# A change to a kernel

A Trainium2 kernel in Tile. Each change is traced through the code before it is run; then its result is given, and at the end why.

## The inputs

From the reference program:

~~~python
D_MODEL = 1024
BATCH = 1
SEQ = 256
DEPTH = 2
HEAD_DIM = 128
MOBA_HEADS = 4
RET_HEADS = 4
MOBA_BLOCK = 256
MOBA_TOPK = 3
MOBA_QCHUNK = 32
RET_CHUNK = 128
CONV_WIDTH = 3
PEER_HEADS = 8
PEER_NKEYS = 128
PEER_NEXPERTS = PEER_NKEYS * PEER_NKEYS
PEER_TOPK = 16
PEER_DKEY = 256
PEER_TOKCHUNK = 128
ROPE_THETA = 10000.0
EPS = 1e-6
N_EVEN = (DEPTH + 1) // 2
N_ODD = DEPTH // 2
MOBA_W = MOBA_HEADS * HEAD_DIM
RET_W = RET_HEADS * HEAD_DIM
EVEN_SPLITS = (MOBA_W, MOBA_W, MOBA_W, RET_W, RET_W, RET_W, RET_W)
EVEN_IN = sum(EVEN_SPLITS)
EVEN_OUT_IN = MOBA_W + RET_W
kernel_name = "moba_retention_shortconv_peer_hybrid"
_drawn_inputs = setup_inputs
def setup_inputs(seed: int = 0) -> dict:
    key = jax.random.key(seed)
    ks = jax.random.split(key, 16)
    f32 = jnp.float32
    nrm = lambda k, shape, sc: jax.random.normal(k, shape, f32) * sc
    return {
        "x": nrm(ks[0], (BATCH, SEQ, D_MODEL), 1.0),
        "norm_mix": 1.0 + nrm(ks[1], (DEPTH, D_MODEL), 0.02),
        "norm_ffn": 1.0 + nrm(ks[2], (DEPTH, D_MODEL), 0.02),
        "even_w_in": nrm(ks[3], (N_EVEN, D_MODEL, EVEN_IN), D_MODEL ** -0.5),
        "even_w_out": nrm(ks[4], (N_EVEN, EVEN_OUT_IN, D_MODEL), EVEN_OUT_IN ** -0.5),
        "odd_w_in": nrm(ks[5], (N_ODD, D_MODEL, 3 * D_MODEL), D_MODEL ** -0.5),
        "odd_conv": nrm(ks[6], (N_ODD, CONV_WIDTH, D_MODEL), CONV_WIDTH ** -0.5),
        "odd_w_out": nrm(ks[7], (N_ODD, D_MODEL, D_MODEL), D_MODEL ** -0.5),
        "peer_w_q": nrm(ks[8], (DEPTH, D_MODEL, PEER_HEADS * PEER_DKEY), D_MODEL ** -0.5),
        "peer_sub_keys": nrm(ks[9], (DEPTH, PEER_HEADS, 2, PEER_NKEYS, PEER_DKEY // 2), (PEER_DKEY // 2) ** -0.5),
        "peer_u": nrm(ks[10], (DEPTH, PEER_NEXPERTS, D_MODEL), D_MODEL ** -0.5),
        "peer_v": nrm(ks[11], (DEPTH, PEER_NEXPERTS, D_MODEL), 0.1),
        "final_norm": 1.0 + nrm(ks[12], (D_MODEL,), 0.02),
    }
def setup_inputs(seed=0):
    import zlib
    import numpy as np
    out = dict(_drawn_inputs(seed))
    spreads = {}
    factors = {'norm_ffn': 5.115, 'final_norm': 2.886}
    for name, (base, spread) in spreads.items():
        noise = np.random.default_rng([zlib.crc32(name.encode()), seed]).standard_normal(out[name].shape)
        drawn = base * np.exp(spread * noise) if base else spread * noise
        out[name] = __import__('jax').numpy.asarray(drawn.astype(out[name].dtype))
    for name, factor in factors.items():
        out[name] = (out[name] * factor).astype(out[name].dtype)
    return out
~~~

## The kernel

This version passes the check below. Parts that the changes do not touch are left out, as marked.

~~~python
from contextlib import ExitStack
import numpy as np
import concourse.bass as bass
import concourse.tile as tile
from concourse import mybir
from concourse._compat import with_exitstack
F32 = mybir.dt.float32
F32R = mybir.dt.float32r
BF16 = mybir.dt.bfloat16
U32 = mybir.dt.uint32
AF = mybir.ActivationFunctionType
OP = mybir.AluOpType
AX = mybir.AxisListType
PSUM = bass.MemoryType.PSUM
P = 128
S = 256
D = 1024
ND = D // P
EPS = 1e-6
HD = 128
SCALE = HD ** -0.5
NH = 4
PH = 8
NK = 128
TK = 16
NPAIR = 2 * PH
NEG = -3.0e38
WIDTHS = [TK // (a + 1) for a in range(TK)]
STARTS = [sum(WIDTHS[:a]) for a in range(TK)]
NC = sum(WIDTHS)
TG = 96
TD = S - TG
STEPS = TG
SUB = 32
RAW = 8
ROWS = 2
# ... lines 37 to 49 stand in the diff
C_ST = C_IO + P
C_DS = C_ST + TK
C_IB = C_DS + TK
C_ONE = C_IB + TK
C_N = C_ONE + 1
M_COS = 0
M_SIN = M_COS + 2 * HD
M_MASK = M_SIN + 2 * HD
M_DEC = M_MASK + 3 * P
M_N = M_DEC + NH * 3 * P
def shape_constants():
    c = np.zeros((P, C_N), np.float32)
    c[:, C_ID:C_ID + P] = np.eye(P)
    c[:, C_IO:C_IO + P] = np.arange(P)[None, :]
    c[:, C_ONE] = 1.0
    c[:, C_ST:C_ST + TK] = np.array(STARTS)[None, :]
# ... lines 66 to 75 left out
    for th in range(2):
# ... lines 77 to 92 left out
class Stream:
    SPLIT = 2
    def __init__(self, ctx, tc, srcs):
        self.nc = tc.nc
        self.srcs = srcs
        self.raw_pool = ctx.enter_context(tc.tile_pool(name="wraw", bufs=RAW))
        self.hi_pool = ctx.enter_context(tc.tile_pool(name="whi", bufs=3))
# ... lines 100 to 102 left out
        self.raw = {}
        self.part = {}
# ... lines 105 to 110 left out
        t = self.raw_pool.tile([P, D], F32, tag="raw", name=f"raw{i}")
        src = self.srcs[i]
        (self.nc.scalar if len(src) > 2 and src[2] else self.nc.sync).dma_start(t, src[0])
        self.raw[i] = t
    def whole(self, i):
        return self.srcs[i][1] is None
    def _split(self):
# ... lines 118 to 121 left out
        t = self.raw.pop(i)
        pools = self.more if i < self.end and i % 5 > 2 else (self.hi_pool, self.lo_pool)
        hi = pools[0].tile([P, D], F32R, tag="hi", name=f"hi{i}")
        lo = pools[1].tile([P, D], BF16, tag="lo", name=f"lo{i}")
        self.nc.scalar.copy(hi, t)
        eng = self.nc.gpsimd if self.srcs[i][1] else self.nc.vector
        eng.tensor_tensor(lo, t, hi.bitcast(F32), OP.subtract)
        self.part[i] = (hi, lo)
# ... lines 130 to 136 left out
    def ahead(self, extra=0):
        n = len(self.srcs)
        while True:
            if self.nl < n and self.free(self.nl - RAW):
                self._load()
            elif self.ns < min(n, self.nu + extra + self.depth()) and self.ns < self.nl:
                self._split()
            else:
                return
    def next(self, ahead=True):
        if ahead:
            self.ahead(1)
        i = self.nu
        self.nu += 1
        if self.whole(i):
            self.ns = max(self.ns, i + 1)
            return self.raw.pop(i)
        return self.part.pop(i)
@with_exitstack
def trunk_kernel(ctx, tc, x, small, cst, mcst, ew_in, ew_out, ow_in, ow_out, wq, keys, pu, pv, pun, gains, out):
# ... lines 157 to 161 left out
    pers = ctx.enter_context(tc.tile_pool(name="pers", bufs=1))
    ps_acc = ctx.enter_context(tc.tile_pool(name="ps_acc", bufs=1, space=PSUM))
# ... lines 164 to 171 left out
    def peer_srcs(l):
        r = [(wq[l, f], f not in (1, 2)) for f in range(NPAIR)]
        r += [(pu[l, i], None) for i in range(NK) if i not in PRE]
        r += [(pv[l, i], None, i % 2 == 1) for i in range(NK)]
        return r
    srcs += peer_srcs(0)
    OF = [b * ND + k for k in range(ND) for b in (1, 2, 0)]
    srcs += [(ow_in[f], i not in (1, 2) and i % 4 != 3) for i, f in enumerate(OF)]
    srcs += [(ow_out[c], c % 2 == 0 and c < 6) for c in range(ND)]
    srcs += peer_srcs(1)
    h = pers.tile([P, 2, D], F32, tag="h", name="h")
    C = pers.tile([P, C_N], F32, tag="cst", name="cst")
    G = pers.tile([P, 7 * ND], F32, tag="small", name="small")
    KO = pers.tile([P, NPAIR * NK], F32, tag="ko", name="ko")
    ident = C[:, C_ID:C_ID + P]
    iota = C[:, C_IO:C_IO + P]
    Xb = pers.tile([P, ND, S], BF16, tag="xb", name="xb")
    XF = pers.tile([P, ND, TD], F32, tag="xf", name="xf")
    XG = pers.tile([P, 2, D], F32, tag="xg", name="xg")
    IG = pers.tile([P, 2, TG], F32, tag="ig", name="ig")
    xv = {}
    st = Stream(ctx, tc, srcs)
    def hid_tile(name):
        return ps_hid.tile([P, 512], F32, tag="hid", name=name)
    def side_tile(name):
        return ps_side.tile([P, 512], F32, tag="side", name=name)
    def acc_tile(n, name):
        return ps_acc.tile([P, 512], F32, tag=f"acc{n}", name=name)
    uid = [0]
# ... lines 201 to 225 stand in the diff
        t = slice(th * P, (th + 1) * P)
        c = slice(col * 512, (col + 1) * 512)
        return [
            lambda: pe.matmul(acc, ah[:, t], hi[:, c], start=first, stop=False),
# ... lines 230 to 236 stand in the diff
            w = st.next()
            p = part(i)
            for a in range(4):
                run(v_mm(w, p, accs[a], a // 2, a % 2, i == 0, False))
        each(n - 2)
        each(n - 1)
        ws = [st.next(), st.next(ahead=False)]
        ps = [part(n - 2), part(n - 1)]
# ... lines 245 to 253 stand in the diff
        t = pool.tile([P, n], F32, tag="rs_t", name=nm("t"))
        v.tensor_scalar(ms, ssq, 1.0 / dim, EPS, op0=OP.mult, op1=OP.add)
        act.activation(t, ms, AF.Sqrt)
        v.reciprocal(y, t)
        v.tensor_tensor(t, y, y, OP.mult)
        v.tensor_tensor(t, t, ms, OP.mult)
        v.tensor_scalar(t, t, -0.5, 1.5, op0=OP.mult, op1=OP.add)
        v.tensor_tensor(y, y, t, OP.mult)
        return y
    Z = pers.tile([P, S], BF16, tag="z", name="z")
    def busy(n):
        ps = hid_tile(nm("busy"))
        for _ in range(n):
            pe.matmul(ps[:, :S], Z[:, :P], Z, start=True, stop=True)
    def new_x2():
        xv["x2"] = pers.tile([P, ND, 2, S], F32R, tag="x2", name=nm("x2"))
    class Sums:
        def __init__(self):
            self.w = pers.tile([P, 2, 8], F32, tag="nw", name=nm("nw"))
        def table(self):
            act.activation(self.w[:, 0, 6:7], C[:, C_ONE:C_ONE + 1], AF.Sqrt)
        def square(self, a, junk):
            th, ch = a // 2, a % 2
            act.activation(junk, h[:, th, ch * 512:(ch + 1) * 512], AF.Square, accum_out=self.w[:, th, ch:ch + 1])
        def col(self, th, i):
            return self.w[:, th, i:i + 1]
        def scale(self, th):
            return self.col(th, 7)
        def mean0(self, th):
            v.tensor_scalar(self.col(th, 2), self.col(th, 0), 1.0 / D, EPS, op0=OP.mult, op1=OP.add)
        def root(self, th):
            act.activation(self.col(th, 3), self.col(th, 1), AF.Sqrt, scale=1.0 / D, bias=self.col(th, 2))
        def rstd(self, th):
            w = [self.col(th, i) for i in range(8)]
            v.scalar_tensor_tensor(w[5], w[1], 1.0 / D, w[2], op0=OP.mult, op1=OP.add)
            v.reciprocal(w[4], w[3])
            v.scalar_tensor_tensor(w[6], w[4], w[5], w[4], op0=OP.mult, op1=OP.mult)
            v.tensor_scalar(w[6], w[6], -0.5, 1.5, op0=OP.mult, op1=OP.add)
            v.tensor_tensor(w[7], w[4], w[6], OP.mult)
    class Norm(Sums):
# ... lines 294 to 301 stand in the diff
            self.table()
        def turn(self, a):
            th, ch = a // 2, a % 2
            if th == 0:
                for j in range(2):
# ... lines 307 to 319 stand in the diff
                                       op0=OP.mult, op1=OP.subtract)
                if k % 2:
                    gp.tensor_copy(Xb[:, kk - 1:kk + 1, :], x2[:, kk - 1:kk + 1, 0, :].bitcast(F32))
        def done(self, a, junk):
            if a == 1:
                self.turn(0)
            if a < 3:
                self.square(a, junk)
            if a == 1:
                self.mean0(0)
                self.root(0)
            if a == 2:
# ... lines 332 to 368 stand in the diff
            x2 = xv["x2"]
            v.tensor_tensor(XF, x2[:, :, 0, TG:].bitcast(F32), x2[:, :, 1, TG:].bitcast(F32), OP.add)
            v.tensor_tensor(XF, XF, ps[:, None, TG:].to_broadcast([P, ND, TD]), OP.mult)
            v.scalar_tensor_tensor(XG[:TG, 0, :], h[:TG, 0, :], self.scale(0)[:TG], XG[:TG, 1, :],
                                   op0=OP.mult, op1=OP.mult)
            act.copy(XG[:TG, 1, :], XG[:TG, 0, :])
            for q in range(2):
                gp.dma_start(XG[TG:, q, :], XG[q * SUB:(q + 1) * SUB, 0, :])
    class Final(Sums):
        def __init__(self, xs, g):
            super().__init__()
            self.xs = xs
            self.g = g
        def warm(self):
            nc.sync.dma_start(self.g, gains[2])
            self.table()
        def gained(self, a, eng):
            th, c = a // 2, slice(a % 2 * 512, (a % 2 + 1) * 512)
            eng.tensor_tensor(self.xs[:, th, c], h[:, th, c], self.g[:, c], OP.mult)
        def done(self, a, junk):
            self.square(a, junk)
            if a < 2:
                self.gained(a, gp)
            if a % 2:
                self.mean0(a // 2)
                self.root(a // 2)
            if a == 3:
                self.rstd(0)
                self.gained(2, v)
                self.gained(3, v)
                for ch in range(2):
                    self.put(0, ch, v)
                self.rstd(1)
                for ch in range(2):
                    self.put(1, ch, act if ch else v)
        def put(self, th, ch, eng):
            c = slice(ch * 512, (ch + 1) * 512)
            x = self.xs[:, th, c]
            if eng is act:
                act.activation(x, x, AF.Copy, scale=self.scale(th))
            else:
                v.tensor_scalar(x, x, self.scale(th), None, op0=OP.mult)
# ... lines 411 to 414 left out
    class Pump:
# ... lines 416 to 420 left out
        def run(self, budget):
            self.credit = min(self.credit + budget, max(2 * budget, 3.0))
            while self.q and self.q[0][0] <= self.credit:
                c, f = self.q.pop(0)
                self.credit -= c
                if f is not None:
# ... lines 427 to 429 left out
        def flush(self):
            while self.q:
                f = self.q.pop(0)[1]
                if f is not None:
                    f()
    def split_act(c2, cb, k, src, t, alone=False):
        act.copy(c2[:, k, 0, t], src)
        if alone:
            act.copy(cb[:, k, t], src)
        v.tensor_tensor(c2[:, k, 1, t], src, c2[:, k, 0, t].bitcast(F32), OP.subtract)
        if not alone:
            gp.tensor_copy(cb[:, k, t], c2[:, k, 0, t].bitcast(F32))
    def load_keys(l):
        for c in (slice(0, 4 * NK), slice(4 * NK, NPAIR * NK)):
            gp.dma_start(KO[:, c], keys[l][:, c])
    def even_mixer(before, norm):
        with tc.tile_pool(name=nm("mix"), bufs=1) as mp, tc.tile_pool(name=nm("mix2"), bufs=2) as mp2:
            st.deep(mp2, 4 * len(GORD) + ND)
            M = mp.tile([P, M_N], F32, tag="mcst", name="mcst")
            nc.sync.dma_start(M[:, :M_MASK], mcst[:, :M_MASK])
            c2 = mp.tile([P, ND, 2, S], F32R, tag="c2", name="c2e")
            cb = mp.tile([P, ND, S], BF16, tag="cb", name="cbe")
# ... lines 452 to 454 left out
            def rope(g, gacc, th):
                def f():
                    accs = gacc[g]
                    t1 = mp2.tile([P, NH, HD], F32, tag="rt1", name=nm("rt1"))
                    t2 = mp2.tile([P, NH, HD], F32, tag="rt2", name=nm("rt2"))
                    a = accs[th].rearrange("p (h d) -> p h d", h=NH)
# ... lines 461 to 463 left out
                    r = before.scale(th)
                    def times(o, x, y, n):
                        v.scalar_tensor_tensor(o, x, r, y[:, None, :].to_broadcast([P, NH, n]),
# ... lines 467 to 474 left out
            def rope_tr(g, th):
                def f():
                    src = roped.pop((g, th))
                    ps = side_tile(nm("rtr"))
                    for hh in range(NH):
                        pe.transpose(ps[:, hh * P:(hh + 1) * P], src[:, hh, :], ident)
# ... lines 481 to 483 left out
            def moba_scores(hh):
                def f():
# ... lines 486 to 492 left out
                    rg_ = [slice(0, P), slice(P, 3 * P)]
# ... lines 494 to 496 left out
                    for th in range(2):
                        act.activation(sb[:, rg_[th]], sb[:, rg_[th]], AF.Exp, bias=w[:, 2 + th:3 + th], scale=SCALE,
# ... lines 499 to 504 left out
            def moba_tr(hh):
                def f():
                    sb = probs.pop(hh)
                    ps = side_tile(nm("mt"))
                    for b in range(3):
                        pe.transpose(ps[:, b * P:(b + 1) * P], sb[:, b * P:(b + 1) * P], ident)
# ... lines 511 to 514 left out
            def moba_av(hh):
                def f():
                    t = pT[hh]
                    c = slice(hh * HD, (hh + 1) * HD)
# ... lines 519 to 522 left out
                    split_act(c2, cb, hh, ps[:, :S], slice(0, S))
# ... lines 524 to 537 left out
            def ret_av(hh):
                def f():
                    t = rT[hh]
                    c = slice(hh * HD, (hh + 1) * HD)
# ... lines 542 to 551 left out
            def ret_norm():
                r = rsqrt_of(mp, rss.rearrange("p a h -> p (a h)"), 2 * NH, HD)
                for th in range(2):
                    for hh in range(NH):
                        c = slice(hh * HD, (hh + 1) * HD)
                        v.scalar_tensor_tensor(ro[:, th, c], ro[:, th, c], r[:, th * NH + hh:th * NH + hh + 1],
                                               nat[6][:, th, c], op0=OP.mult, op1=OP.mult)
            def ret_tr(hh):
                def f():
                    ps = side_tile(nm("rt"))
                    for th in range(2):
                        pe.transpose(ps[:, th * P:(th + 1) * P], ro[:, th, hh * HD:(hh + 1) * HD], ident)
                    split_act(c2, cb, NH + hh, ps[:, :S], slice(0, S), True)
                return f
            def evac(g, gacc, fn):
                def f():
                    for th in range(2):
                        if th == 0 and g == 2:
                            v.tensor_scalar(nat[g][:, th, :], gacc[g][th], before.scale(th), None, op0=OP.mult)
                        else:
                            act.activation(nat[g][:, th, :], gacc[g][th], fn, scale=before.scale(th))
# ... lines 573 to 605 left out
            for n, g in enumerate(GORD):
                gacc[g] = accs = [acc_tile((1 - n % 2) * 2 + th, nm("ea")) for th in range(2)]
                for q in range(4):
                    w = st.next()
                    todo = []
                    for d in range(2):
                        p = (xv["x2"][:, 2 * q + d, 0, :], xv["x2"][:, 2 * q + d, 1, :], Xb[:, 2 * q + d, :])
                        todo += [v_mm(w, p, accs[th], th, d, q + d == 0, q + d == 4) for th in range(2)]
                    if n + q == 0:
                        for m in range(3):
                            run([t[m] for t in todo])
                    else:
                        for t in todo:
                            run(t)
                    run(steps[n * 4 + q])
            late = {0: [ret_norm], 3: [ret_tr(0), ret_tr(1)], 4: [ret_tr(2)], 5: [ret_tr(3)]}
            def each(i):
                if i == 2:
                    norm.warm()
                run(late.get(i, []))
# ... lines 626 to 632 stand in the diff
            cb = mp.tile([P, ND, S], BF16, tag="cb", name="cbo")
            st.deep(mp2, 4 * ND)
            rs = mp.tile([P, 2, S], F32, tag="rs", name="rs")
            us = [acc_tile(i, nm("u"))[:, :S + 2] for i in range(2)]
            for u in us:
                v.memset(u[:, 0:2], 0.0)
# ... lines 639 to 659 stand in the diff
                split_act(c2, cb, k, z, slice(0, S))
# ... lines 661 to 667 stand in the diff
            few = pool.tile([P, ROWS, D], F32, tag="grow", name=nm("grow"))
            self.rows = [few[:, i, :] for i in range(ROWS)]
            self.acc = [pool.tile([P, D], F32, tag=f"gacc{q}", name=nm("gacc")) for q in range(3)]
            self.hid = pool.tile([P, STEPS], F32, tag="ghid", name=nm("ghid"))
            self.known = 0
            self.rate = 0.0
# ... lines 674 to 679 stand in the diff
        def row(self, s_):
            return self.rows[s_] if s_ < ROWS else self.rows[s_ % (ROWS + MORE)]
        def issue(self):
            while (self.i < self.TOTAL and (self.i < self.known or self.known == STEPS)
                   and self.i < self.c + len(self.rows)):
                s_ = self.i
                self.i += 1
                table = pun if s_ < STEPS else pv.rearrange("l i p d -> (l i p) d")
                gp.indirect_dma_start(self.row(s_), None, table,
                                      bass.IndirectOffsetOnAxis(IG[:, 0, s_ % STEPS:s_ % STEPS + 1].bitcast(U32), 0))
        def consume(self):
            s_ = self.c
            r = self.row(s_)
            j = s_ % STEPS
            q = j // SUB
            w = self.hid[:, j:j + 1]
            if s_ < STEPS:
                v.scalar_tensor_tensor(r, r, 1.0, XG[:, q % 2, :], op0=OP.mult, op1=OP.mult, accum_out=w)
# ... lines 698 to 706 stand in the diff
                v.scalar_tensor_tensor(self.acc[q][:TG], r[:TG], w[:TG], self.acc[q - 1][:TG], op0=OP.mult, op1=OP.add)
                v.tensor_scalar(self.acc[q][TG:], r[TG:], w[TG:], None, op0=OP.mult)
                self.part(q - 1)
            else:
# ... lines 711 to 716 stand in the diff
                v.tensor_tensor(h[:TG, 0, :], self.acc[a][:TG], h[:TG, 0, :], OP.add)
        def part(self, q):
            gp.dma_start(self.acc[0][q * SUB:(q + 1) * SUB, :], self.acc[q][TG:, :])
        def step(self):
            self.credit += self.rate
            while self.credit >= 1.0 and self.c < self.i:
                self.credit -= 1.0
                self.consume()
                self.issue()
            self.credit = min(self.credit, 3.0)
    def peer(l, before, norm):
        with tc.tile_pool(name=nm("hg"), bufs=1) as hp:
            HG = hp.tile([P, NK, TD], F32, tag="hg", name=nm("hg"))
            flat = HG.rearrange("p i t -> p (i t)")
            off = [SCR]
            def scr(n):
                o = off[0]
                off[0] += n
                assert off[0] <= NK * TD
                return flat[:, o:o + n]
            skT = KO
            qT = [scr(S) for _ in range(2)]
            hk = NPAIR // 2 * NK
            SC = [[None, scr(hk)] for _ in range(2)]
            first_late = off[0] // TD
            for s_ in SC:
                s_[0] = scr(hk)
            m1, m2 = SC[0][0], SC[1][0]
            def sc(th, f):
                o = f % PH * NK
                return SC[th][f // PH][:, o:o + NK]
            V = [scr(NPAIR * TK) for _ in range(2)]
            IU = [scr(NPAIR * TK) for _ in range(2)]
            IF = [scr(NPAIR * TK) for _ in range(2)]
            cand = [scr(PH * NC) for _ in range(2)]
            dI = [scr(PH * TK) for _ in range(2)]
            top = scr(2 * PH * TK)
            PU = [scr(PH * TK) for _ in range(2)]
            PF = [scr(PH * TK) for _ in range(2)]
            r1 = [scr(PH * TK) for _ in range(2)]
            r2 = [scr(PH * TK) for _ in range(2)]
# ... lines 758 to 760 left out
            ga = Gather(hp)
            def slot_of(i):
                k = PRE[i]
                return ga.acc[k - 11] if k >= 11 else flat[:, k * D:(k + 1) * D]
# ... lines 765 to 770 left out
            def top16(todo):
                for val, _, s_ in todo:
                    v.max(val[:, :8], s_)
                for val, idx, s_ in todo:
                    v.max_index(idx[:, :8].bitcast(U32), val[:, :8], s_)
                for val, _, s_ in todo:
                    v.match_replace(s_, in_to_replace=val[:, :8], in_values=s_, imm_value=NEG)
                for val, _, s_ in todo:
                    v.max(val[:, 8:], s_)
                for val, idx, s_ in todo:
                    v.max_index(idx[:, 8:].bitcast(U32), val[:, 8:], s_)
            def scores(f):
                ps = side_tile(nm("sc"))
                for th in range(2):
                    pe.matmul(ps[:, th * NK:(th + 1) * NK], qT[f % 2][:, th * P:(th + 1) * P],
                              skT[:, f * NK:(f + 1) * NK], start=True, stop=True)
                for th in range(2):
                    act.activation(sc(th, f), ps[:, th * NK:(th + 1) * NK], AF.Copy, scale=before.scale(th))
# ... lines 789 to 794 left out
            def stage2_build(th, hf):
                def g():
                    hs = slice(hf * HH, (hf + 1) * HH)
# ... lines 798 to 801 left out
                    for a in range(TK // 2):
                        w = WIDTHS[a]
                        v.tensor_tensor(cc[:, :, STARTS[a]:STARTS[a] + w],
                                        vv[:, :, 0, a:a + 1].to_broadcast([P, HH, w]), vv[:, :, 1, 0:w], OP.add)
                    mid = TK // 2
                    v.tensor_tensor(cc[:, :, STARTS[mid]:], vv[:, :, 0, mid:],
                                    vv[:, :, 1, 0:1].to_broadcast([P, HH, mid]), OP.add)
# ... lines 809 to 819 left out
            def c4(o):
                return C[:, None, None, o:o + TK].to_broadcast(n4)
            M1 = m1.rearrange("p (h k a) -> p h k a", h=HH, k=TK)
            M2 = m2.rearrange("p (h k a) -> p h k a", h=HH, k=TK)
            def extract(th, hf):
                hs = slice(hf * HH, (hf + 1) * HH)
# ... lines 826 to 829 left out
                def f0():
# ... lines 831 to 833 left out
                    v.scalar_tensor_tensor(dd, dd, CODE, C[:, None, C_DS:C_DS + TK].to_broadcast([P, HH, TK]),
# ... lines 835 to 841 left out
                return [
                    (0.7, f0),
                    (1.2, lambda: v.tensor_tensor(M1, pf[:, :, :, None].to_broadcast(n4), c4(C_ST), OP.is_ge)),
                    (1.2, lambda: v.tensor_tensor(M2, M1, dd[:, :, None, :].to_broadcast(n4), OP.mult)),
                    (1.2, lambda: v.tensor_reduce(of(r1[th]), M2, axis=AX.X, op=OP.add)),
                    (0.7, f1),
                    (1.2, lambda: v.tensor_tensor(M1, b3[:, :, :, None].to_broadcast(n4), c4(C_IB), OP.is_equal)),
                    (1.2, lambda: v.tensor_tensor(M2, M1, ii[:, :, 1:2, :].to_broadcast(n4), OP.mult)),
                    (1.2, lambda: v.tensor_reduce(of(r2[th]), M2, axis=AX.X, op=OP.add)),
                ]
            def gates(th):
# ... lines 853 to 855 left out
                v.tensor_tensor(g3, t3, t3[:, :, 0:1].to_broadcast([P, PH, TK]), OP.subtract)
# ... lines 857 to 859 left out
            def gates_norm(th):
# ... lines 861 to 865 left out
                v.tensor_tensor(g3, g3, s1[:, :, None].to_broadcast([P, PH, TK]), OP.mult)
            def spread(w, src, hf):
                if hf == 0:
                    for q in range(3):
                        gp.dma_start(IG[TG:, w, q * SUB:(q + 1) * SUB], src[q * SUB:(q + 1) * SUB, :SUB])
                    v.tensor_copy(IG[:TG, w, :SUB], src[:TG, SUB:2 * SUB])
                else:
                    v.tensor_copy(IG[:TG, w, SUB:], src[:TG, 2 * SUB:])
            def places(hf):
                c = slice(hf * 2 * SUB, (hf + 1) * 2 * SUB)
                v.tensor_scalar(ex[:TG, 0, c], r1[0][:TG, c], float(NK), float(l * NK * NK), op0=OP.mult, op1=OP.add)
                v.tensor_tensor(ex[:TG, 1, c].bitcast(U32), ex[:TG, 0, c], r2[0][:TG, c], OP.add)
                spread(0, ex[:, 1, :], hf)
                ga.known = STEPS if hf else SUB
                ga.issue()
            def shares():
                for hf in range(2):
                    spread(1, gw[:, :PH * TK], hf)
            def idx_tr():
                ps = [side_tile(nm("it")) for _ in range(2)]
                for th in range(2):
                    n = PH * TK
                    for j, src in enumerate((r1[th], r2[th], gw[:, th * n:(th + 1) * n])):
                        pe.transpose(ps[th][:, j * P:(j + 1) * P], src, ident)
                    t = slice(0, P - TG) if th == 0 else slice(P - TG, TD)
                    src = ps[th][:, :3 * P].rearrange("p (j t) -> p j t", j=3)[:, :, TG if th == 0 else 0:]
                    act.copy(idxT[:, :3, t], src)
                    act.activation(idxT[:, 3, t], src[:, 2, :], AF.Copy, scale=-1.0)
            def chain(th, hf):
                pump.add((1.0, stage2_build(th, hf)))
# ... lines 896 to 904 stand in the diff
                    pump.add((1.35, stage1(0, f - 1, f)))
                    if f <= HH * 2:
                        pump.add((1.35, stage1(1, f - 1, f)))
                    if f == HH * 2:
                        chain(0, 0)
                        pump.add((0.6, lambda: places(0)))
                    if early:
                        i = early.pop(0)
                        nc.sync.dma_start(slot_of(i), pu[l, i])
                pump.run(3.2)
            ga.widen()
            ga.issue()
            def after_first():
                scores(NPAIR - 1)
                pump.add((1.35, stage1(0, NPAIR - 1, NPAIR)))
# ... lines 920 to 929 left out
            def onehots(g):
                A, B = KO.rearrange("p (n t i) -> p n t i", t=GT, i=P)[:, g % 2 * 2:g % 2 * 2 + 2].rearrange(
                    "p n t i -> n p t i")
                for j in range(GT):
                    t = g * GT + j
                    act.activation(B[:, j], iota, AF.Abs, bias=idxT[:, 1, t:t + 1], scale=-1.0)
                for j in range(GT):
                    t = g * GT + j
                    act.activation(B[:, j], B[:, j], AF.Relu, bias=idxT[:, 2, t:t + 1], scale=idxT[:, 3, t:t + 1])
                v.tensor_tensor(A, iota[:, None, :].to_broadcast([P, GT, P]),
                                idxT[:, 0, g * GT:(g + 1) * GT][:, :, None].to_broadcast([P, GT, P]), OP.is_equal)
                ohs[g] = (A, B)
            def g_mm(g):
                A, B = ohs.pop(g)
                ps = acc_tile(2 + g % 2, nm("G")) if g % 4 < 2 else side_tile(nm("G"))
# ... lines 945 to 947 left out
            def g_put(g, ps, n):
                t = slice(g * GT, (g + 1) * GT)
                src = ps.rearrange("p (t i) -> p i t", t=GT)
                if n < NK:
# ... lines 952 to 954 left out
            gst = {"g": -1, "credit": 0.0, "rate": 0.0}
            def slot(n):
                g = gst["g"]
                if g < 0 or g >= NG:
                    return
                gst["credit"] += gst["rate"]
                if gst["credit"] < 1.0:
                    return
                gst["credit"] -= 1.0
# ... lines 964 to 967 left out
                gst["g"] = g + 1
            def dense_u(i):
                w = slot_of(i) if i in PRE else st.next()
                ps = acc_tile(i % 4, nm("hid")) if i % 4 < 2 else hid_tile(nm("hid"))
                for k in range(ND):
                    pe.matmul(ps[:, :TD], w[:, k * P:(k + 1) * P], XF[:, k, :], start=k == 0, stop=k == ND - 1)
                    if k == ND // 2 - 1:
# ... lines 975 to 977 left out
            def weight_parts(j, low=True):
                raw = st.raw[first + j]
                whi[j] = st.hi_pool.tile([P, D], F32R, tag="hi", name=nm("vhi"))
# ... lines 981 to 983 left out
            def weight_rest(j):
                raw = st.raw[first + j]
                wlo[j] = st.lo_pool.tile([P, D], BF16, tag="lo", name=nm("vlo"))
                v.tensor_tensor(wlo[j], raw, whi[j].bitcast(F32), OP.subtract)
            first = st.nu + NK - len(PRE)
            for i in range(NK):
# ... lines 990 to 992 left out
                if i == NK - 1:
                    gst["rate"] = 1.0
                    while gst["g"] < NG:
                        slot(i)
                T = max(gst["g"], 0) * GT
                if T < TD:
                    act.activation(HG[:, i, T:], ps[:, T:TD], AF.Gelu)
                if T > 0:
                    act.activation(ps[:, :T], ps[:, :T], AF.Gelu)
                    v.tensor_tensor(HG[:, i, :T], ps[:, :T], HG[:, i, :T], OP.mult)
                slot(i + 1)
                if gst["g"] < 0:
                    if i == first_late - 2:
                        pump.flush()
                    if pump.q:
                        pump.run(1.4)
                    else:
                        gst["g"] = 0
# ... lines 1011 to 1017 stand in the diff
                    weight_parts(i - NK + QUIET + 1)
            upool.close()
            vpool = ExitStack()
            vp = vpool.enter_context(tc.tile_pool(name=nm("vp"), bufs=3))
            OT = XG.rearrange("p q d -> p (q d)")[:, :ND * S].rearrange("p (b t) -> p b t", b=ND)
            assert ga.c >= STEPS
            ga.rate = (ga.TOTAL - ga.c) / (NK - 14.0)
            vo = [acc_tile(b, nm("vo")) for b in range(4)]
            vo += [side_tile(nm("vo")) for _ in range(2)] + [hid_tile(nm("vo")) for _ in range(2)]
            def row_parts(j):
                hsb[j] = hs, hb = [vp.tile([P, 2, TD], F32R, tag="hs", name=nm("hs")),
                                   vp.tile([P, TD], BF16, tag="hb", name=nm("hb"))]
                act.copy(hs[:, 0, :], HG[:, j, :])
                act.copy(hb, HG[:, j, :])
            def row_rest(j):
# ... lines 1033 to 1037 left out
            for i in range(NK):
# ... lines 1039 to 1045 left out
                if i == NK - 8:
                    norm.warm()
                w = st.next()
                m = dict(start=i == 0, skip_group_check=True)
                if i not in SPL:
                    for b in range(ND):
                        pe.matmul(vo[b][:, :TD], w[:, b * P:(b + 1) * P], HG[:, i, :], stop=False, **m)
                else:
                    hi, lo, (hs, hb) = whi.pop(i), wlo.pop(i), hsb.pop(i)
                    for b in range(ND):
                        pe.matmul(vo[b][:, :2 * TD], hi[:, b * P:(b + 1) * P], hs, stop=i == NK - 1, **m)
                    for b in range(ND):
                        pe.matmul(vo[b][:, :TD], lo[:, b * P:(b + 1) * P], hb, stop=i == NK - 1, **m)
                if i > 1:
                    ga.step()
                if i == 3:
                    v.memset(OT[:, :, :TG], 0.0)
            while ga.c < ga.TOTAL:
                ga.consume()
            ga.fold()
            for b in range(ND):
                act.copy(OT[:, b, TG:], vo[b][:, TD:2 * TD])
                v.tensor_tensor(OT[:, b, TG:], vo[b][:, :TD], OT[:, b, TG:], OP.add)
            fq = [acc_tile(a, nm("fq")) for a in range(4)]
            for a in range(4):
                th, ch = a // 2, a % 2
                for b in range(4):
                    pe.transpose(fq[a][:, b * P:(b + 1) * P], OT[:, ch * 4 + b, th * P:(th + 1) * P], ident)
                c = slice(ch * 512, (ch + 1) * 512)
                v.tensor_tensor(h[:, th, c], fq[a], h[:, th, c], OP.add)
                norm.done(a, fq[a])
            vpool.close()
    with tc.manual_schedule():
        norms = [Norm(0)]
        nc.sync.dma_start(G, small)
        nc.sync.dma_start(C[:, :P], cst[:, :P])
        for th in range(2):
            (nc.scalar if th else nc.sync).dma_start(h[:, th, :], x[th])
        nc.sync.dma_start(C[:, P:], cst[:, P:])
        v.memset(Z, 0.0)
        act.activation(norms[0].w[:, 0, 6:7], Z[:, 0:1], AF.Sqrt)
# ... lines 1087 to 1093 stand in the diff
        peer(0, a, b)
        a = Norm(3)
        odd_mixer(b, a)
        peer(1, a, Final(KO.rearrange("p (a d) -> p a d", a=2), XF.rearrange("p k t -> p (k t)")[:, :D]))
def kernel(**inputs):
    import concourse.bacc as bacc
    from concourse.bass_utils import run_bass_kernel_spmd
    a = {n: np.asarray(t) for n, t in inputs.items()}
    def ct(t):
        return np.ascontiguousarray(t)
    c, m = shape_constants()
    gains = np.stack([a["norm_mix"][0], a["norm_ffn"][0], a["norm_mix"][1], a["norm_ffn"][1], a["final_norm"]])
    conv = a["odd_conv"][0].reshape(3, ND, P).transpose(2, 1, 0).reshape(P, 3 * ND)
    small = np.concatenate([conv] + [gains[i].reshape(ND, P).T for i in range(4)], axis=1)
    arrays = {
# ... lines 1109 to 1113 left out
        "ew_out": ct(a["even_w_out"][0].reshape(ND, P, D)),
        "ow_in": ct(a["odd_w_in"][0].reshape(ND, P, 3 * ND, P).transpose(2, 1, 0, 3)).reshape(3 * ND, P, D),
        "ow_out": ct(a["odd_w_out"][0].reshape(ND, P, D)),
        "wq": ct(a["peer_w_q"].reshape(2, ND, P, NPAIR, P).transpose(0, 3, 2, 1, 4)).reshape(2, NPAIR, P, D),
        "keys": ct(a["peer_sub_keys"].reshape(2, NPAIR, NK, P).transpose(0, 3, 1, 2)).reshape(2, P, NPAIR * NK),
        "pu": ct(a["peer_u"].reshape(2, NK, P, ND, P).transpose(0, 1, 4, 3, 2)).reshape(2, NK, P, D),
        "pv": ct(a["peer_v"].reshape(2, NK, P, D)),
        "pun": ct(a["peer_u"].reshape(2 * NK * P, D)),
# ... lines 1122 to 1130 left out
~~~

## The check

Each version is built for the chip and then run in the instruction-level simulator with its race detector on. The run must end, and the outputs must be finite and agree with the reference within bounds. A version can fail by a data race, a semaphore race, a deadlock, NaN or inf, wrong values, a read of memory that it has not written, or a refusal by the build. The simulator fills memory that was never written with NaN and refuses most reads of bytes that still belong to an earlier tile. Tile gives a tile its slot at its first write; tiles of one tag take their slots in the order in which the code first writes them, while other ready work may be reordered; a deadlock over slots is found when the kernel is built.

## Change 1, to the kernel above

~~~diff
--- before.py
+++ after.py
@@ -37,13 +37,14 @@
 MORE = 4
 GT = 4
 SCR = 11 * D
-UPTO = 134
+UPTO = 126
 SPL = [i for i in range(NK) if i % 2 or i % 8 == 4]
 CODE = 64.0
 WHOLE = 1.5 * 2.0 ** 23
 PRE = {5 * k: k for k in range(11)} | {70: 11, 85: 12, 100: 13}
 AHEAD = 3
 QUIET = 4
+CALM = 11
 NG = TD // GT
 C_ID = 0
 C_IO = C_ID + P
@@ -201,25 +202,32 @@
     def nm(s):
         uid[0] += 1
         return f"{s}{uid[0]}"
-    def u_tile(A2, Ab, mid=None, first=False, ps=None):
+    def u_tile(A2, Ab, ps=None):
         hi, lo = st.next()
         if ps is None:
             ps = hid_tile(nm("hid"))
         def one(k, s_):
             pe.matmul(ps[:, :S], hi[:, k * P:(k + 1) * P], A2[:, k, s_, :], start=k == 0 and s_ == 0, stop=False)
-        if first:
-            for s_ in range(2):
-                for k in range(ND):
-                    one(k, s_)
-        else:
-            for k in range(ND):
-                one(k, 0)
-                one(k, 1)
-        if mid is not None:
-            mid()
+        for k in range(ND):
+            one(k, 0)
+            one(k, 1)
         for k in range(ND):
             pe.matmul(ps[:, :S], lo[:, k * P:(k + 1) * P], Ab[:, k, :], start=False, stop=k == ND - 1)
         return ps
+    def u_pair(A2, Ab, tail):
+        ws = [st.next(), st.next(ahead=False)]
+        pss = [hid_tile(nm("hid")) for _ in range(2)]
+        for k in range(ND):
+            for s_ in range(2):
+                for (hi, lo), ps in zip(ws, pss):
+                    pe.matmul(ps[:, :S], hi[:, k * P:(k + 1) * P], A2[:, k, s_, :], start=k == 0 and s_ == 0,
+                              stop=False)
+            if k == 0:
+                tail()
+        for (hi, lo), ps in zip(ws, pss):
+            for k in range(ND):
+                pe.matmul(ps[:, :S], lo[:, k * P:(k + 1) * P], Ab[:, k, :], start=False, stop=k == ND - 1)
+        return pss
     def v_mm(w, part, acc, th, col, first, last):
         hi, lo = w
         ah, al, ab = part
@@ -230,7 +238,7 @@
             lambda: pe.matmul(acc, al[:, t], hi[:, c], start=False, stop=False),
             lambda: pe.matmul(acc, ab[:, t], lo[:, c], start=False, stop=last),
         ]
-    def v_phase(n, part, each, done):
+    def v_phase(n, part, each, norm):
         accs = [acc_tile(i, nm("acc")) for i in range(4)]
         for i in range(n - 2):
             each(i)
@@ -245,9 +253,11 @@
         for a in range(4):
             for j in range(2):
                 run(v_mm(ws[j], ps[j], accs[a], a // 2, a % 2, False, j == 1))
+                if a == 3 and j == 0:
+                    norm.amid()
             v.tensor_tensor(h[:, a // 2, (a % 2) * 512:(a % 2 + 1) * 512], accs[a],
                             h[:, a // 2, (a % 2) * 512:(a % 2 + 1) * 512], OP.add)
-            done(a, accs[a])
+            norm.done(a, accs[a])
     def rsqrt_of(pool, ssq, n, dim):
         ms = pool.tile([P, n], F32, tag="rs_ms", name=nm("ms"))
         y = pool.tile([P, n], F32, tag="rs_y", name=nm("y"))
@@ -294,8 +304,8 @@
         def __init__(self, gi):
             super().__init__()
             self.gi = gi
-            self.wb = pers.tile([P, 2, P], F32, tag="nwb", name=nm("nwb"))
             self.ps = {}
+            self.turned = False
         def warm(self):
             if self.gi in (1, 3):
                 nc.sync.dma_start(XG[:, 1, :], gains[self.gi // 2])
@@ -307,13 +317,13 @@
                     self.ps[ch, j] = acc_tile(j, nm("xt")) if ch else side_tile(nm("xt"))
             for k in range(4):
                 kk = ch * 4 + k
-                o = (k % 2 * 2 + th) * P
-                pe.transpose(self.ps[ch, k // 2][:, o:o + P], h[:, th, kk * P:(kk + 1) * P], ident)
-        def parts(self, ch):
+                o = (k // 2 * 2 + th) * P
+                pe.transpose(self.ps[ch, k % 2][:, o:o + P], h[:, th, kk * P:(kk + 1) * P], ident)
+        def parts(self, ch, ks=range(4)):
             x2 = xv["x2"]
-            for k in range(4):
+            for k in ks:
                 kk = ch * 4 + k
-                ps = self.ps[ch, k // 2][:, k % 2 * S:(k % 2 + 1) * S]
+                ps = self.ps[ch, k % 2][:, k // 2 * S:(k // 2 + 1) * S]
                 gain = G[:, (3 + self.gi) * ND + kk:(3 + self.gi) * ND + kk + 1]
                 act.activation(x2[:, kk, 0, :], ps, AF.Copy, scale=gain)
                 v.scalar_tensor_tensor(x2[:, kk, 1, :], ps, gain, x2[:, kk, 0, :].bitcast(F32),
@@ -332,37 +342,41 @@
                 self.turn(1)
                 self.rstd(0)
                 self.mean0(1)
+                new_x2()
             if a == 3:
-                new_x2()
-                self.turn(2)
+                if not self.turned:
+                    self.turn(2)
                 self.parts(0)
-                self.turn(3)
-                self.square(a, junk)
-                self.parts(1)
-                self.root(1)
-                st.ahead(0)
-                self.rstd(1)
+                self.junk = junk
+        def amid(self):
+            self.turn(2)
+            self.turned = True
+        def tail(self):
+            self.turn(3)
+            self.parts(1)
+            self.square(3, self.junk)
+            self.root(1)
+            self.rstd(1)
         def first(self, junk):
             new_x2()
             for a in (0, 2, 1, 3):
                 self.turn(a)
-            self.parts(0)
+            self.parts(0, (0,))
             st._split()
+            self.parts(0, (1, 2, 3))
             st._split()
             self.parts(1)
+            st.ahead(0)
             for a in range(4):
                 self.square(a, junk)
             for th in range(2):
                 self.mean0(th)
                 self.root(th)
                 self.rstd(th)
-            st.ahead(0)
         def spread(self):
-            for th in range(2):
-                v.tensor_scalar(self.wb[:, th], ident, 0.0, self.scale(th), op0=OP.mult, op1=OP.add)
             ps = side_tile(nm("rb"))
             for th in range(2):
-                pe.matmul(ps[:, th * P:(th + 1) * P], self.wb[:, th], ident, start=True, stop=True)
+                pe.matmul(ps[:, th * P:(th + 1) * P], self.scale(th).to_broadcast([P, P]), ident, start=True, stop=True)
             return ps[:, :S]
         def rows(self):
             ps = self.spread()
@@ -626,7 +640,7 @@
             def part(i):
                 c = EC[i]
                 return c2[:, c, 0, :], c2[:, c, 1, :], cb[:, c, :]
-            v_phase(ND, part, each, norm.done)
+            v_phase(ND, part, each, norm)
     def odd_mixer(before, norm):
         with tc.tile_pool(name=nm("mix"), bufs=1) as mp, tc.tile_pool(name=nm("mix2"), bufs=2) as mp2:
             c2 = mp.tile([P, ND, 2, S], F32R, tag="c2", name="c2o")
@@ -639,21 +653,23 @@
             for k in range(ND):
                 u = us[k % 2]
                 w = [G[:, k * 3 + j:k * 3 + j + 1] for j in range(3)]
-                ps = u_tile(xv["x2"], Xb, first=k == 0)
                 if k == 0:
+                    ps, pt = u_pair(xv["x2"], Xb, before.tail)
                     rb = before.spread()
                     act.copy(rs[:, 0], rb)
                     v.tensor_tensor(rs[:, 1], rb, rs[:, 0], OP.mult)
                     load_keys(1)
+                else:
+                    ps = u_tile(xv["x2"], Xb)
                 cg = mp2.tile([P, S], F32, tag="cg", name=nm("cg"))
                 v.tensor_tensor(cg, ps[:, :S], rs[:, 1], OP.mult)
-                ps = u_tile(xv["x2"], Xb)
+                ps = u_tile(xv["x2"], Xb) if k else pt
                 v.tensor_tensor(u[:, 2:], ps[:, :S], cg, OP.mult)
                 y = mp2.tile([P, S], F32, tag="y", name=nm("y"))
                 v.tensor_scalar(y, u[:, 0:S], w[0], None, op0=OP.mult)
                 v.scalar_tensor_tensor(y, u[:, 1:S + 1], w[1], y, op0=OP.mult, op1=OP.add)
                 v.scalar_tensor_tensor(y, u[:, 2:S + 2], w[2], y, op0=OP.mult, op1=OP.add)
-                ps = u_tile(xv["x2"], Xb)
+                ps = u_tile(xv["x2"], Xb, None if k else acc_tile(2, nm("hid")))
                 z = mp2.tile([P, S], F32, tag="z", name=nm("z"))
                 v.tensor_tensor(z, ps[:, :S], y, OP.mult)
                 v.tensor_tensor(z, z, rs[:, 0], OP.mult)
@@ -661,7 +677,7 @@
             def each(i):
                 if i == 2:
                     norm.warm()
-            v_phase(ND, lambda c: (c2[:, c, 0, :], c2[:, c, 1, :], cb[:, c, :]), each, norm.done)
+            v_phase(ND, lambda c: (c2[:, c, 0, :], c2[:, c, 1, :], cb[:, c, :]), each, norm)
     class Gather:
         TOTAL = 2 * STEPS
         def __init__(self, pool):
@@ -674,6 +690,7 @@
             self.i = 0
             self.c = 0
             self.credit = 0.0
+            self.later = {}
         def widen(self):
             t = pers.tile([P, MORE, D], F32, tag="x2", name=nm("rows"))
             self.rows += [t[:, i, :] for i in range(MORE)]
@@ -698,9 +715,10 @@
                 if s_ == SUB - 1:
                     gp.dma_start(XG[TG:, 0, :], XG[2 * SUB:TG, 0, :])
                 if j % SUB == SUB - 1:
-                    c = slice(q * SUB, (q + 1) * SUB)
-                    act.activation(self.hid[:, c], self.hid[:, c], AF.Gelu)
-                    v.tensor_tensor(self.hid[:, c], self.hid[:, c], IG[:, 1, c], OP.mult)
+                    w = self.hid[:, q * SUB:(q + 1) * SUB]
+                    g = IG[:, 1, q * SUB:(q + 1) * SUB]
+                    self.later[s_ + 2] = lambda: act.activation(w, w, AF.Gelu)
+                    self.later[s_ + 4] = lambda: v.tensor_tensor(w, w, g, OP.mult)
             elif j == 0:
                 v.tensor_scalar(self.acc[0], r, w, None, op0=OP.mult)
             elif j % SUB == 0:
@@ -711,6 +729,7 @@
                 v.scalar_tensor_tensor(self.acc[q], r, w, self.acc[q], op0=OP.mult, op1=OP.add)
             if s_ == self.TOTAL - 1:
                 self.part(2)
+            self.later.pop(s_, lambda: None)()
             self.c += 1
         def fold(self):
             for a in (2, 0):
@@ -896,9 +915,11 @@
                 pump.add(*[(2.2, stage2_top(th, a, a + 2)) for a in range(hf * HH, (hf + 1) * HH, 2)])
                 pump.add(*extract(th, hf))
             for f in range(NPAIR):
-                ps = u_tile(xv["x2"], Xb, first=f == 0)
+                if f == 0:
+                    pair = u_pair(xv["x2"], Xb, before.tail)
+                ps = pair[f] if f < 2 else u_tile(xv["x2"], Xb)
                 act.copy(qT[f % 2], ps[:, :S])
-                if f == 0:
+                if f == 1:
                     before.rows()
                 if f:
                     scores(f - 1)
@@ -1011,7 +1032,7 @@
                         gst["rate"] = NG / (2.0 * (NK - 8 - i))
                         onehots(0)
                         onehots(1)
-                ga.rate = 0.85 if gst["g"] < 0 else max(1.0, (UPTO - ga.c) / max(NK - QUIET - i, 1))
+                ga.rate = 0.85 if gst["g"] < 0 else (UPTO - ga.c) / (NK - CALM - i) if i < NK - CALM else 0.6
                 if i < NK - QUIET:
                     ga.step()
                 elif i in (NK - QUIET, NK - QUIET + 2):
@@ -1087,7 +1108,7 @@
         for _ in range(3):
             st._load()
         busy(24)
-        norms[0].first(acc_tile(3, nm("junk")))
+        norms[0].first(hid_tile(nm("junk")))
         a = Norm(1)
         even_mixer(norms[0], a)
         b = Norm(2)
~~~

### Trace

1. The diff, in order.
- Constants: `UPTO` goes from 134 to 126 and `CALM = 11` is new.
- `u_tile` loses `mid`/`first`. `u_pair` is new: two weights, two `hid` banks, with `tail()` called after k=0.
- `v_phase` takes the norm object and calls `norm.amid()` at a=3, j=0.
- `Norm` drops `wb`. `turn`/`parts` permute the transposes over the two `ps` tiles. `new_x2` moves to a=2. `turn(3)`, `parts(1)`, `square(3)`, `root(1)` and `rstd(1)` move into `tail`.
- `first` is reordered. `spread` feeds a broadcast column as the stationary operand.
- Odd mixer: `u_pair` at k=0, with the third result in `acc2`.
- `Gather` defers Gelu and the product through `later`.
- Peer: `u_pair` for f=0,1, `rows` at f=1, and a new rate.
- `first` takes its junk from `hid`.

2. Permuted transposes. `turn` writes kk to `ps[ch, k % 2]` at `o = (k // 2 * 2 + th) * P`. For k=3, th=1 that is tile 1, columns 384..511. `parts` reads `k // 2 * S`, which is 256..511 of tile 1. For k=0 it is tile 0, columns 0..255, with th=0 in 0..127 and th=1 in 128..255. Writer and reader agree.

3. Does `amid` read an unfinished h? It calls `turn(2)`, with th=1, ch=0, so it reads h[:,1,0:512]. The a=2 trip wrote that through `v.tensor_tensor(h[:, a // 2, ...])`, traced earlier. The tiles `ps[0, j]` come from `turn(0)` in `done(1)`. `done(3)` skips a second `turn(2)` by `turned`. From peer, `amid` is never called and `if not self.turned` runs it. `Final` reaches only `peer`, so its lack of `amid` does not matter.

4. `new_x2` at a=2: the remaining matmuls of `v_phase` read c2/cb through `ps`, not `xv["x2"]`. The slot is only taken at the first `parts` write. In peer, the gather rows in that slot are consumed before `ga.fold()`. Closed.

5. `u_pair` operands. At k=0 the pair reads x2[:,0], written by `parts(0)` in `done(3)`. `tail` then traces `parts(1)`, which writes x2[:,4..7], before the k=4 matmuls, and Xb before the lo matmuls. Each `ps` is its own bank, so the two `start=True` groups do not clear each other's bits. `st.next(ahead=False)` follows a `next` whose `ahead(1)` allows one extra split; the depth function is left out.

6. `spread`: the product is sum over p of scale[p]·I[p,n] = scale[n] on every output partition, the same as the removed form. The stationary operand is an fp32 SBUF column with step 0 in a free dimension and dim 0 stepping one partition. Both scales exist by then, since `rstd(0)` ran at a=2 and `rstd(1)` in `tail`.

7. `later`. Each `consume` call has its own `w` and `g`, so late binding is harmless; after the rebinding `w` is not read again in that call. s_=31 schedules 33 and 35; s_=63 schedules 65 and 67; s_=95 schedules 97 and 99. The first readers of the finished shares are s_=96 (columns 0..31), 128 and 160. Every product is traced first. `IG[:, 1]` is read later than before.

8. Rate. While i<117 it is (126-c)/(117-i), so c is near 126 at i=117, and seven trips at 0.6 add about 4. `assert ga.c >= STEPS` needs 96. Do the accumulators hit preloaded weights? acc[0] holds i=70 and is written at s_=96. The rate is 0.85 until g≥0, so at i=70 c is about 60. acc[1] holds i=85 and is written at 128; acc[2] holds i=100 and is written at 160. Closed.

9. PSUM life across the boundary, peer(0) first. Norm(1)'s `ps[1, 0]` and `ps[1, 1]` are `acc_tile(0)` and `acc_tile(1)`, taken in `turn(1)` at a=2. They stay live until `parts(1)` in `tail`. The junk is acc3, last written by `square(3, self.junk)`. In peer the printed lines before `u_pair` allocate only SBUF, and the first `acc_tile` comes in `dense_u`, much later. The two `hid` tiles do not overlap it. The boundary into peer(0) closes.

10. The same for peer(0) → odd_mixer(b). Norm(2) runs `turn(1)` at a=2 of the fq loop: `acc_tile(j, nm("xt"))` for j=0,1 takes tags acc0 and acc1, each with one slot (`ps_acc` has `bufs=1`). `done(3)` no longer runs `turn(3)` or `parts(1)`, so both xt tiles are still owed transposes, `act.activation` reads and v reads. Next the odd mixer runs `us = [acc_tile(i, nm("u"))[:, :S + 2] for i in range(2)]` and `v.memset(u[:, 0:2], 0.0)`. That is the first write of new tiles on acc0 and acc1, and it stands before `for k in range(ND)`, hence before `u_pair(..., before.tail)`.

11. Can the memset get its slot? It needs the release of xt on acc0. That release depends on all accessors of xt, including the `v.scalar_tensor_tensor(x2[:, kk, 1, :], ps, ...)` of `parts(1)`. Those are traced inside `tail`, after the memset, on the same Vector engine. VectorE's queue is strict FIFO by the Trainium skill's TensorE page, so in the written order the memset waits for an instruction behind it.

12. Could reordering rescue it? No data edge runs from the memset to `tail`, so a free scheduler might put `parts(1)` first. But the body is under `with tc.manual_schedule():`, which by its name keeps the written order; its details are not printed. In that order the cycle is: memset u0 → release of xt0 → `parts(1)` on v → memset u0. In the old version `turn(3)` and `parts(1)` ran in `done(3)`, before `us`, so no such cycle existed.

13. Remaining places. `acc_tile(2, nm("hid"))` at k=0: fq[2] on acc2 has been evacuated and used as junk, so it is free. `square(3)` junk on acc3 is next needed only by the odd `v_phase`. odd_mixer → peer(1) has the form of step 9. `first` with `hid` junk: the busy tile is write-only and precedes it. None adds a fault.

14. Weighing. Values, closures, rates and operand forms close. The one fault found is the slot order on acc0/acc1 at the odd mixer: `u` is first written while Norm(2)'s transposes still own both banks and their last readers come later on the same engine. The forecast is a deadlock over slots, found at build. The residual doubt is whether the scheduler may move the memset behind `tail`.

Verdict before the run: it deadlocks (chance of passing: 8 in 100).

### Result

The version deadlocked.

~~~text
DeadlockException: Deadlock detected!
Tile raw304_8084 (needed by I-8085, InstDMACopy from kernel.py::114) is waiting for a slot of tag 'raw' of pool 'wraw' (bufs=8); all of that tag's slots are held by raw296_7879, raw297_7903, raw298_7924, raw299_7942, raw300_7956, raw301_8074, raw302_8076, raw303_8078.
Tile u665_8070 (needed by I-8072, InstMemset from kernel.py::652) is waiting for a slot of tag 'acc0' of pool 'ps_acc' (bufs=1); all of that tag's slots are held by xt659_8026.
Tile hi297_8086 (needed by I-8088, InstTensorCopy from kernel.py::127) is waiting for a slot of tag 'hi' of pool 'whi' (bufs=3); all of that tag's slots are held by hi294_7944, hi295_7958, hi296_8080.
If the tiles on a line above must be live at the same time, raise bufs= for their tag or give some of them another tag.
  line 1148, in kernel: with tile.TileContext(nc) as tc:
~~~

## Trying a fix

Steps 10 and 11 found it: u665 at the memset waits for acc0, held by xt659. The message's hi297 line shows the same slip: its ScalarE copy, also before tail, waits for hi294, whose matmuls from k=4 need tail's parts(1). The memsets and st.deep must follow u_pair.

~~~diff
--- before.py
+++ after.py
@@ -646,9 +646,6 @@
             c2 = mp.tile([P, ND, 2, S], F32R, tag="c2", name="c2o")
             cb = mp.tile([P, ND, S], BF16, tag="cb", name="cbo")
-            st.deep(mp2, 4 * ND)
             rs = mp.tile([P, 2, S], F32, tag="rs", name="rs")
             us = [acc_tile(i, nm("u"))[:, :S + 2] for i in range(2)]
-            for u in us:
-                v.memset(u[:, 0:2], 0.0)
             for k in range(ND):
                 u = us[k % 2]
@@ -656,4 +653,7 @@
                 if k == 0:
                     ps, pt = u_pair(xv["x2"], Xb, before.tail)
+                    st.deep(mp2, 4 * ND - 2)
+                    for uu in us:
+                        v.memset(uu[:, 0:2], 0.0)
                     rb = before.spread()
                     act.copy(rs[:, 0], rb)
~~~

The memsets now follow the last readers of both xt banks. Without the deeper prefetch the pair likely splits only through weight 296, so hi294, hi295 and hi296 fill the three slots and no copy blocks tail. Two weights are then used, so 4 * ND - 2 keeps the same end if deep counts from nu. Its body and depth are left out, which is the main risk; peer(0) crosses a similar boundary without that deepening. Chance of passing: 83 in 100.

The patched version passed the check.

The run confirms that the moved memsets and the moved `st.deep` build and pass together; neither was run alone, and the patched version was not run on a chip. The patch cures the fault for the check. It gives up the deeper prefetch in front of the odd mixer's pair and keeps `u_pair`. That the copy of `hi297` stands before `tail`, the depth, and the count `4 * ND - 2` rest partly on left-out lines.

## Why change 1 failed

The deciding rule for the memset is that a single slot is released after all accessors of its tile and given at the next tile's first write; it comes from the message and the stated Tile rules. Before the change, `done(3)` ran `turn(3)` and `parts(1)`, so the transposes and their reads stood ahead of the odd mixer.

The second cycle is likely, though no run shows it alone. A weight split may not wait, ahead of `tail`, for a slot held by the pair's own weights. Those weights are released only after all of the pair's matmuls that read them, and from k=4 these need ScalarE writes of `parts(1)`, which would stand behind the split's copy. ScalarE's queue is strict FIFO by the Trainium skill's TensorE page. With `st.deep` after `u_pair`, the splits in front of `tail` likely stay within the three slots. The raw line is then likely only a follower.

On a chip. The build stops while the instructions are being ordered, so no program exists and nothing reaches a chip.

The trace in hindsight. The forecast was right, and for the cause in the message's `u665` line: steps 10 and 11 decided it. The result settles step 12's doubt, which rested on the name of `manual_schedule`: no reordering rescued the memset. Step 5 stopped at the left-out depth function and did not ask which hi slot the split would wait for, so a likely second cycle went unexamined; the try moved `st.deep` for it, and no run tested that move alone. Step 9 rested on the printed lines before peer's `u_pair`, with some left out. Step 8's "about 60" is an estimate.

To carry over. When the last uses of a tile are moved into a later callback, check every first write that needs the tile's slot and now stands before the callback. Check also every other instruction, such as a weight split, that stands before the callback on one of its engines and waits for a slot whose release needs the callback.
